# A change to a kernel

A Trainium2 kernel in raw Bass. Each change is traced through the code before it is run; then its result is given, and at the end why.

## The inputs

From the reference program:

~~~python
D_MODEL = 1024
BATCH = 1
SEQ = 512
DEPTH = 2
DEC_BATCH = 1
DEC_SEQ = 256
PAST_LEN = 128
GRID_W = 64
N_BRANCH = 3
BRANCH_WIDTH = D_MODEL // 2
ROPE_THETA = 10000.0
EPS = 1e-6
NEG = -1e30
A_QK_DIM = 64
A_V_DIM = 2 * A_QK_DIM
A_HEADS = BRANCH_WIDTH // A_V_DIM
A_QK_WIDTH = 2 * A_HEADS * A_QK_DIM
Q_BLOCK = 128
B_HEAD_DIM = 64
B_HEADS = BRANCH_WIDTH // B_HEAD_DIM
NA_KH = 8
NA_KW = 16
C_GROUPS = ((128, 1), (512, 4), (2048, 16))
C_HEAD_DIM = 128
C_HEADS_PER_GROUP = BRANCH_WIDTH // C_HEAD_DIM
C_HEADS = len(C_GROUPS) * C_HEADS_PER_GROUP
C_QKV_WIDTH = C_HEADS * C_HEAD_DIM
C_QBLOCK = 64
COL_A_Q = 0
COL_A_K = COL_A_Q + A_QK_WIDTH
COL_A_V = COL_A_K + A_QK_WIDTH
COL_B_Q = COL_A_V + BRANCH_WIDTH
COL_B_K = COL_B_Q + BRANCH_WIDTH
COL_B_V = COL_B_K + BRANCH_WIDTH
COL_C_Q = COL_B_V + BRANCH_WIDTH
COL_C_K = COL_C_Q + C_QKV_WIDTH
COL_C_V = COL_C_K + C_QKV_WIDTH
COL_Z = COL_C_V + C_QKV_WIDTH
COL_G = COL_Z + N_BRANCH * BRANCH_WIDTH
def setup_inputs(seed: int = 0) -> dict:
    key = jax.random.key(seed)
    ks = jax.random.split(key, 22)
    f32 = jnp.float32
    def nrm(k, shape, s):
        return jax.random.normal(k, shape, f32) * s
    def gain(k, shape):
        return 1.0 + 0.02 * jax.random.normal(k, shape, f32)
    return {
        'x_prompt': nrm(ks[0], (BATCH, SEQ, D_MODEL), 1.0),
        'x_sample': nrm(ks[1], (DEC_BATCH, DEC_SEQ, D_MODEL), 1.0),
        'c_prompt': nrm(ks[2], (BATCH, D_MODEL), 1.0),
        'c_sample': nrm(ks[3], (DEC_BATCH, D_MODEL), 1.0),
        'ln_g': gain(ks[4], (DEPTH, D_MODEL)),
        'w_ada': nrm(ks[5], (DEPTH, D_MODEL, 3 * D_MODEL), D_MODEL ** -0.5),
        'b_ada': nrm(ks[6], (DEPTH, 3 * D_MODEL), 0.02),
        'w_in': nrm(ks[7], (DEPTH, D_MODEL, IN_WIDTH), D_MODEL ** -0.5),
        'qn_a': gain(ks[8], (DEPTH, A_QK_DIM)),
        'kn_a': gain(ks[9], (DEPTH, A_QK_DIM)),
        'lam_q1': nrm(ks[10], (DEPTH, A_QK_DIM), 0.1),
        'lam_k1': nrm(ks[11], (DEPTH, A_QK_DIM), 0.1),
        'lam_q2': nrm(ks[12], (DEPTH, A_QK_DIM), 0.1),
        'lam_k2': nrm(ks[13], (DEPTH, A_QK_DIM), 0.1),
        'subln_a': gain(ks[14], (DEPTH, A_V_DIM)),
        'qn_b': gain(ks[15], (DEPTH, B_HEAD_DIM)),
        'kn_b': gain(ks[16], (DEPTH, B_HEAD_DIM)),
        'rpb_b': nrm(ks[17], (DEPTH, B_HEADS, 2 * NA_KH - 1, 2 * NA_KW - 1), 0.1),
        'qn_c': gain(ks[18], (DEPTH, C_HEAD_DIM)),
        'kn_c': gain(ks[19], (DEPTH, C_HEAD_DIM)),
        'w_br': nrm(ks[20], (DEPTH, N_BRANCH, BRANCH_WIDTH, D_MODEL), BRANCH_WIDTH ** -0.5),
        'w_out': nrm(ks[21], (DEPTH, D_MODEL, D_MODEL), D_MODEL ** -0.5),
    }
def setup_inputs(seed=0):
    import zlib
    import numpy as np
    out = dict(_drawn_inputs(seed))
    spreads = {}
    factors = {'ln_g': 6.128,
     'qn_a': 8.0,
     'kn_a': 8.0,
     'lam_q1': 8.0,
     'lam_k1': 8.0,
     'lam_q2': 16.746,
     'lam_k2': 4.44,
     'subln_a': 8.0,
     'qn_b': 8.0,
     'kn_b': 8.0,
     'rpb_b': 8.0,
     'qn_c': 8.0,
     'kn_c': 8.0}
    for name, (base, spread) in spreads.items():
        noise = np.random.default_rng([zlib.crc32(name.encode()), seed]).standard_normal(out[name].shape)
        drawn = base * np.exp(spread * noise) if base else spread * noise
        out[name] = __import__('jax').numpy.asarray(drawn.astype(out[name].dtype))
    for name, factor in factors.items():
        out[name] = (out[name] * factor).astype(out[name].dtype)
    return out
~~~

## The kernel

This version passes the check below. Parts that the changes do not touch are left out, as marked.

~~~python
from contextlib import ExitStack
import math
import numpy as np
import concourse.bass as bass
from concourse import mybir
F32 = mybir.dt.float32
F32R = mybir.dt.float32r
BF16 = mybir.dt.bfloat16
U16 = mybir.dt.uint16
ALU = mybir.AluOpType
ACT = mybir.ActivationFunctionType
AX = mybir.AxisListType
P = 128
D = 1024
DEPTH = 2
SEQ, DEC = 512, 256
TOK = SEQ + DEC
KC = D // P
BW = D // 2
HK = BW // P
TILES = TOK // P
# ... lines 22 to 26 left out
GROUPS = ((0, SEQ // P, SEQ), (SEQ // P, DEC // P, DEC))
COLS = ((0, SEQ), (SEQ, DEC))
HEADS = 4
# ... lines 30 to 55 left out
PLACE = {w: i for i, (_, w, _) in enumerate(PRODUCTS)}
# ... lines 57 to 80 left out
    def head(kind, h, g=0, middle=False):
# ... lines 82 to 101 left out
    for kind in MERGE_ORDER:
# ... lines 103 to 107 left out
LAYER_UNITS = [layer_units(l) for l in range(DEPTH)]
UNITS = [u for units in LAYER_UNITS for u in units]
AT = {u: n for n, u in enumerate(UNITS)}
# ... lines 111 to 136 left out
def normed_in_order(l):
    if l == 0:
        return [(half, k) for k in range(KC) for half in range(2)]
    return [(half, k) for half in range(2) for k in range(KC)]
def opened(u):
    if u[0] == "q":
        _, l, kind, h, g, t = u
# ... lines 144 to 161 left out
def narrow(a):
    return a[1] == "C" and a[3] < GROUPS[0][1]
# ... lines 164 to 174 left out
def steps():
    out = [{} for _ in range(6)]
    for n, a in enumerate(OPENED):
        if a is None:
            continue
        at = [n, n + 1, n + 2] * 2
# ... lines 181 to 187 left out
def turned_events():
    out = []
    for n, u in enumerate(UNITS):
        if n >= 3 and OPENED[n - 3] is not None and by_rows(OPENED[n - 3]):
            out.append(("y", OPENED[n - 3]))
        if n >= 2 and UNITS[n - 2][0] in "qa":
# ... lines 194 to 202 stand in the diff
        return [("q", *u[1:5], half) for half in range(2)]
    if u[0] == "a":
        return [u]
    if u[0] in "sb":
# ... lines 207 to 237 left out
    out, before = {}, 0
# ... lines 239 to 244 left out
        before = max(before + 1, free + 1, AT[LAYER_UNITS[p[1]][0]] + 8, min(free + 3, FIRST_USE[p] - 3))
# ... lines 246 to 258 left out
    def at(self, event):
        return self.sem, self.value[event]
    def inc(self, event):
        assert self.order[self.told] == event, (self.order[self.told], event)
        self.told += 1
        return self.sem, self.unit
def build(nc, x_in, c_in, w, w_gate, w_branch, w_mod, w_first, rows, cols, ada_first, rpb, ident_in, sum_in, rope_a, rope_c, mask_c, mask_s, mask_b, lam_c, y):
    ctx = ExitStack()
    with ctx:
        place = [16512]
        t_at = {}
        def sb(name, shape, dt=F32, offset=None):
            size = int(np.prod(shape[1:])) * (2 if dt == U16 else 4)
            at = place[0] if offset is None else offset
            t = nc.alloc_sbuf_tensor_at(name, shape, dt, offset=at)
            if offset is None:
                place[0] += -(-size // 32) * 32
            t_at[name] = at
            return t
        act_hi = sb("act_hi", [P, KC, TOK], F32R)
        act_lo = sb("act_lo", [P, KC, TOK], F32R)
        normed = sb("normed", [P, KC, TOK], F32, t_at["act_lo"])
        w_hi, w_lo, w_raw, w_ada = [], [], [], []
        for b in range(RING):
            w_hi.append(sb(f"w_hi{b}", [P, PIECE], F32R))
            w_lo.append(sb(f"w_lo{b}", [P, PIECE], F32R))
            w_raw.append(sb(f"w_raw{b}", [P, PIECE], F32, t_at[f"w_lo{b}"]))
            w_ada.append(sb(f"w_ada{b}", [P, KC, ADA], F32, t_at[f"w_hi{b}"]))
        merged = sb("merged", [P, KC, TOK])
        yz_hi = sb("yz_hi", [P, HK, TOK], F32R)
        yz_lo = sb("yz_lo", [P, HK, TOK], F32R)
        y_t = sb("y_t", [P, HK, TOK], F32, t_at["yz_lo"])
        for b, name in enumerate(("yz_hi", "yz_lo"), RING):
            w_hi.append(sb(f"w_hi{b}", [P, PIECE], F32R, t_at[name]))
# ... lines 293 to 298 stand in the diff
        first_at = ([t_at["w_hi2"], t_at["w_hi3"]] + [t_at["yz_hi"] + 4 * KC * 256 * i for i in range(3)]
                    + [t_at["qkv0"]])
        first_slots = (0, 1, 2, 3, 4, 5, 2, 3)
        first_bufs = [sb(f"first_ada{i}", [P, KC, 256], F32, at) for i, at in enumerate(first_at)]
        first_ada = [first_bufs[i] for i in first_slots]
# ... lines 304 to 308 left out
        assert 2 * (256 + 160) + 2048 <= 3 * TOK + 9 * P
        probs = [sb(f"probs{b}", [P, 1024]) for b in range(2)]
        sig = sb("sig", [P, 2, 512], F32, t_at["probs0"])
        prod = sb("prod", [P, 2, 512], F32, t_at["probs1"])
        first_row = sb("first_row", [P, 2, 256], F32, t_at["probs1"] + 4 * 512)
        row_lam = sb("row_lam", [P, 256], F32, t_at["probs0"])
# ... lines 315 to 320 left out
        qk = sb("qk", [P, 256])
# ... lines 322 to 350 left out
        ident = sb("ident", [P, P])
# ... lines 352 to 390 left out
        ps_score = pt("ps_score", 2)
        ps_pt = pt("ps_pt", 2)
        ps_pv = pt("ps_pv", 1)
        ps_tr = pt("ps_tr", 1)
        def sem(name):
            return ctx.enter_context(nc.semaphore(name))
        def tally(name, events, unit=1):
            return Tally(sem(name), events, unit)
# ... lines 399 to 405 left out
        items = [u for u in UNITS if u[0] == "q"]
# ... lines 407 to 429 left out
        y_kept = [tally(f"y_kept{b}", [(l, p) for l in layers for p in range(b, 2 * KC, 3)], unit=16) for b in range(3)]
# ... lines 431 to 450 left out
        xn_ready = tally("xn_ready", [(l, *c) for l in layers for c in normed_in_order(l)])
        hi_ready = tally("hi_ready", [(l, *c) for l in layers for c in normed_in_order(l)])
        lo_ready = tally("lo_ready", [(l, *c) for l in layers for c in normed_in_order(l)])
# ... lines 454 to 460 left out
        sq_ready = tally("sq_ready", items)
        ssq_ready = tally("ssq_ready", [u for u in items if not heads_first(u)])
        ln_ready = tally("ln_ready", items)
        rstd_ready = tally("rstd_ready", items)
        cos_done = tally("cos_done", roped)
        sin_done = tally("sin_done", roped)
        rope_done = tally("rope_done", roped)
        newton_step = tally("newton_step", [(u, n) for u in items for n in range(3)])
# ... lines 469 to 474 stand in the diff
        ntop_ready = tally("ntop_ready", ATT)
        exp_ready = tally("exp_ready", ATT)
        rden_ready = tally("rden_ready", ATT)
        mix_ready = tally("mix_ready", [a for a in ATT if a[1] == "A"])
        weight_ready = tally("weight_ready", [a for a in ATT if not narrow(a)])
# ... lines 480 to 482 left out
        v_moved = tally("v_moved", [(l, h, t) for l in layers for h in range(HEADS) for t in range(4)], unit=16 * 5)
# ... lines 484 to 538 left out
        ROPE = dict(A=(cos_a, 32), C=(cos_c, 64))
        def slot_of(kind, half, k):
            return (k + 1) % KC if half == 0 and kind in "AB" else k
        def move_views(a, spare, n):
            src = a[:, n, 0:SEQ].rearrange("p (x r k) -> p r k x", r=4, k=8) if n < KC else spare
# ... lines 544 to 547 left out
        def out_views(k, dst):
            prompt = merged[:, k, 0:SEQ].rearrange("p (r k x) -> p r k x", r=4, k=8)
            return ((dst[:, 0:SEQ].rearrange("p (x r k) -> p r k x", r=4, k=8), prompt),
                    (dst[:, SEQ:TOK], merged[:, k, SEQ:TOK]))
        def bank_of(u):
            return (AT[u] % 2) * 512
        def made(u, c0, c1):
            bank = bank_of(u)
            return dict(proj=ps_proj, score=ps_score, turned=ps_pt)[bank_key(u)[0]][:, bank + c0:bank + c1]
        def tile_of(kind, h, g, part, t):
            if kind == "C" and g == 2:
                return own_v[:, t % 5, :] if part == 2 else own_qk[:, t % 2, part, :]
            if kind == "B" and h >= 2 and part == 2 and t == 0:
                return own_v[:, h - 1, :]
            b = 2 if kind == "C" and g == 1 else h % 2
            return qkv[b][:, part, t * P:(t + 1) * P]
# ... lines 564 to 572 stand in the diff
            if second(a):
                return probs[0][:, 512 * (n // 2) + 256 + n % 2 * P:512 * (n // 2) + 256 + (n % 2 + 1) * P]
            return probs_t[:, n * P:(n + 1) * P]
        def near_blocks(t):
            return (t, t + 1) if t < 3 else (0, 3)
        def bias_part(t):
            return 0 if t < 3 else t - 2
        def blocks(kind, t):
            g0, n, keys = GROUPS[group_of(t)]
            if kind == "A":
                return [(b * P, 0, g0 + b, slice(0, P)) for b in range(n)]
            if kind == "B":
                tiles = near_blocks(t) if t < 4 else (4, 5)
                return [(m * 512 + b * P, 0, vt, slice(64 * m, 64 * m + 64))
                        for m in range(2) for b, vt in enumerate(tiles)]
            return ([(b * P, 0, g0 + b, slice(0, P)) for b in range(2)]
                    + [(256 + (g - 1) * P, g, t, slice(0, P)) for g in (1, 2)])
        def near(n):
            first = AT[LAYER_UNITS[UNITS[n][1]][0]]
# ... lines 592 to 596 left out
        def _(sp):
            rel_base = RPB_ALL - (RPB_PAD + 7 * 31 + 15)
            def load_biases(l, h):
                if h == 0:
                    sp.wait_ge(*xn_ready.at((l, 1, KC - 1)))
                else:
                    sp.wait_ge(*bias_ready.at((l, h - 1, 3)))
                for m in range(2):
                    src = rpb[l, 2 * h + m]
                    sp.dma_start(rel_p[:, m, :], bass.AP(src.tensor, src.offset + (rel_base + 8 - RP),
                                                         [[1, 16], [31, 8], [1, RP]])).then_inc(rel_p_in.sem, 16)
                for m in range(2):
                    src = rpb[l, 2 * h + m]
# ... lines 610 to 613 left out
            def move_values(l, h, t):
                sp.wait_ge(*act_read.at(("q", l, "C", h, 0, t)))
                if h == 0:
                    sp.wait_ge(*pv_ready.at((l, "B", 2, 3)))
# ... lines 618 to 621 left out
            def load_first(k):
                if first_slots[k] in first_slots[:k]:
                    sp.wait_ge(*first_done.at(first_slots.index(first_slots[k])))
                sp.dma_start(first_ada[k][:], w_first[k]).then_inc(first_in[k], 16)
            for k in range(KC):
                sp.dma_start(merged[:, k, :], x_in[:, k, :]).then_inc(x_loaded[k], 16)
            for dst, src in ((ada_b, ada_first), (sums, sum_in)):
                sp.dma_start(dst[:], src).then_inc(first_small_in, 16)
# ... lines 630 to 650 left out
            def load_branch(g):
# ... lines 652 to 656 left out
                sp.dma_start(wb_raw[b][:], w_branch[ALL_GROUPS.index(g)]).then_inc(*wb_in[b].inc(g))
            def load_back(l, kind):
                sp.wait_ge(*proj_ready.at(("b", l, MERGE_ORDER[MERGE_ORDER.index(kind) - 1], SUPER - 1, 3)))
# ... lines 660 to 673 left out
            for p in PIECES:
# ... lines 675 to 684 left out
                if p == PIECES[2]:
                    for k in range(3, KC - 2):
                        load_first(k)
                    for dst, src in ((ident, ident_in), (cos_a, rope_a)):
                        sp.dma_start(dst[:], src).then_inc(consts_in, 16)
# ... lines 690 to 695 left out
                if p == PIECES[4]:
                    for dst, src in ((mb_bits, mask_b), (cos_c, rope_c), (mc_bits, mask_c), (ms_bits, mask_s)):
                        sp.dma_start(dst[:], src).then_inc(later_in, 16)
# ... lines 699 to 716 left out
        def _(pool):
# ... lines 718 to 720 left out
            def biases(l, h):
                for part, last in enumerate((2, 3, 4, 5)):
# ... lines 723 to 726 left out
                    if h > 0:
                        pool.wait_ge(*masked.at((l, "B", h - 1, last)))
# ... lines 729 to 750 left out
        def _(pe):
# ... lines 752 to 758 left out
            def claim(u):
                before = BEFORE_IN_BANK[u]
                if bank_key(u)[0] == "score" and u[1] > 0:
                    pe.wait_ge(*ntop_ready.at((u[1] - 1, "C", HEADS - 1, TILES - 1)))
# ... lines 763 to 862 left out
            def mean_squares(l, half):
                c0, n = COLS[half]
                pe.wait_ge(*sq_added.at((l, last_square(l, half))))
                pe.matmul(ps_pt[:, half * 512:half * 512 + n], ones[:], sq_sum[half][:], start=True, stop=True
                          ).then_inc(*ms_ready.inc((l, half)))
            def scores(a):
                l, kind, h, t = a
                g0, n, _ = GROUPS[group_of(t)]
# ... lines 871 to 876 stand in the diff
                    before = ATT[ATT_AT[a] - 1]
                    pe.wait_ge(*(exp_ready if before[1] == "A" else ntop_ready).at(before))
                if narrow(a):
                    v = qkv[h % 2][:, 1, :]
                    for g in range(3):
                        c0, m = (0, keys) if g == 0 else (keys + (g - 1) * P, P)
                        for i in range(4):
                            k = tile_of("C", h, g, 1, t)
                            if g == 0:
                                k = bass.AP(v.tensor, v.offset + 32 * i,
                                            [v.ap[0], [32 * ((i + 1) % 4 - i), 2], [P, 4], [1, 32]])
                            op = pe.matmul(ps_score[32 * i:32 * i + 32, c0:c0 + m],
                                           tile_of("C", h, g, 0, t)[:, 32 * i:32 * i + 32], k, start=True, stop=True)
                elif kind == "C":
                    for g in range(3):
                        lo, m = (0, keys) if g == 0 else (keys + (g - 1) * P, P)
# ... lines 893 to 907 stand in the diff
                pe.wait_ge(*(exp_ready if narrow(a) else weight_ready).at(a))
                if a[1:] == ("A", 0, 0):
                    pe.wait_ge(*dve_read.at(("q", a[0], "A", 0, 0, TILES - 1)))
                if ATT_AT[a] and not second(a):
                    pe.wait_ge(*pt_act.at(ATT[ATT_AT[a] - 1]))
                for n, (c0, *_rest) in enumerate(blocks(kind, t)):
                    op = pe.transpose(crossed_probs(a)[:, n * P:(n + 1) * P], probs[ATT_AT[a] % 2][:, c0:c0 + P], ident[:])
                op.then_inc(*pt_ready.inc(a))
            def values(a):
# ... lines 917 to 922 left out
                if narrow(a):
                    pe.wait_ge(*v_moved.at((l, h, 3)))
                    for n in range(4):
                        _, g, vt, vc = blk[n]
# ... lines 927 to 933 left out
                if kind == "B":
                    for n in range(2):
                        for m in range(2):
                            _, g, vt, vc = blk[2 * m + n]
# ... lines 938 to 941 left out
                else:
                    for n, (_, g, vt, vc) in enumerate(blk):
# ... lines 944 to 947 left out
            def turn_y(a):
                if TURNED_BEFORE[("y", a)]:
                    pe.wait_ge(*turned_out.at(TURNED_BEFORE[("y", a)]))
                pe.wait_ge(*y_ready.at(a))
                pe.transpose(turned_y(a), y_tok[:], ident[:]).then_inc(*turned_t.inc(("y", a)))
            def turn_unit(u):
# ... lines 954 to 963 stand in the diff
                                       start=True, stop=True)
                op.then_inc(*turned_t.inc(("t", u)))
            pe.wait_ge(ones_set, 3)
            pe.wait_ge(c_ready, 1)
# ... lines 968 to 970 left out
            for n, u in enumerate(UNITS):
                l = u[1]
                a0, a1, a2, a3, u1, u2, u3 = near(n)
                at = n - AT[LAYER_UNITS[l][0]]
# ... lines 975 to 1010 left out
                if u[0] == "q":
                    _, _, kind, h, g, t = u
# ... lines 1013 to 1066 left out
        def _(act):
# ... lines 1068 to 1072 left out
            def high_part(p):
                b, n, c0 = SLOT_OF[p], WIDTH[p[0]], 0
                act.wait_ge(*w_in[b].at(p))
                if p == PIECES[0]:
                    c0 = 384
                    act.activation(w_hi[b][:, 0:c0], w_raw[b][:, 0:c0], ACT.Copy).then_inc(begin_hi_ready, 1)
                act.activation(w_hi[b][:, c0:n], w_raw[b][:, c0:n], ACT.Copy).then_inc(*w_hi_ready.inc(p))
            def squares(l, n):
# ... lines 1081 to 1085 left out
                act.activation(dst, merged[:, f, c0:c0 + m], ACT.Square).then_inc(*sq_all.inc((l, n)))
# ... lines 1087 to 1089 left out
            def copy_first(k):
# ... lines 1091 to 1093 left out
                act.activation(first_row[:, k % 2, :], ps_pv[:, k % 2 * 256:k % 2 * 256 + 256],
                               ACT.Copy).then_inc(*first_copied.inc(k))
# ... lines 1096 to 1103 left out
            def normed_high(l, half, k):
                c0, n = COLS[half]
                at = slot_of("A", half, k)
                act.wait_ge(*xn_ready.at((l, half, k)))
# ... lines 1108 to 1137 left out
                        high_part(PIECES[k - 3])
            def move_high(l, n):
                act.wait_ge(*proj_ready.at(("q", l, "B", 3, 0, 3)))
                if n > 0:
                    act.wait_ge(*hi_moved.at((l, n - 1)))
                dst, src = move_views(act_hi, yz_hi[:, 0, 0:SEQ], n)
                act.activation(dst, src, ACT.Copy).then_inc(*hi_moved.inc((l, n)))
            def turn_out(u):
# ... lines 1146 to 1173 stand in the diff
                    act.activation(mod_new[:, u[2] % 2, :], ps_tr[:, 0:6], ACT.Copy).then_inc(*turned_out.inc(("t", u)))
            def turn_out_y(a):
                l, kind, h, t = a
                act.wait_ge(*turned_t.at(("y", a)))
                if kind == "C":
                    may_store(l, "B")
                dst, src = y_t[:, h, t * P:(t + 1) * P], turned_y(a)
                if kind == "A" and t < 4:
                    v = y_t[:, h, :]
                    dst = bass.AP(v.tensor, v.offset + 4 * t, [v.ap[0], [1, 4], [P, 4], [16, 8]])
                    src = src.rearrange("p (x r k) -> p x r k", x=4, r=4)
                act.activation(dst, src, ACT.Copy,
                               scale=sub_gain[:] if kind == "A" else 1.0).then_inc(*turned_out.inc(("y", a)))
            def may_store(l, kind):
                act.wait_ge(*park_done.at((l, kind)))
            def park(l, kind):
                act.wait_ge(*yz_ready.at(("z", l, kind, 7)))
                act.dma_start(parked[len(PARKED) * l + PARKED.index(kind)], y_t[:]).then_inc(*park_done.inc((l, kind)))
            def take_y(a):
# ... lines 1193 to 1203 left out
                else:
                    act.activation(y_t[:, h, t * P:(t + 1) * P], ps_pv[:, c1:c1 + P], ACT.Copy).then_inc(*y_out.inc(a))
            def take(u):
                bank = bank_of(u)
                act.wait_ge(*proj_ready.at(u))
                if u[0] == "q":
                    _, _, kind, h, g, t = u
                    if heads_first(u):
                        segs = SEGS[kind]
                        d = 256 // segs
                        if items.index(u) >= 2:
                            act.wait_ge(*newton_step.at((items[items.index(u) - 2], 2)))
# ... lines 1216 to 1221 left out
                    if kind == "B" and h >= 2 and t > 0 or (kind, h, g) == ("C", 0, 0) and t >= 4:
                        act.wait_ge(*pv_ready.at((l, "B", h - 2 if kind == "B" else 2, 3 if t < 4 else 5)))
                    dst = v_new[:, t, :] if kind == "C" and g == 0 and t < 4 else tile_of(kind, h, g, 2, t)
                    act.activation(dst, made(u, 256, 384), ACT.Copy).then_inc(*act_read.inc(u))
                elif u[0] == "a":
                    act.activation(mod_row[:, u[2] % 2, :], ps_proj[:, bank:bank + ADA], ACT.Copy).then_inc(*act_read.inc(u))
# ... lines 1228 to 1244 left out
            def copy_probs(a):
# ... lines 1246 to 1249 left out
                if second(a):
                    by_head = [v.rearrange("p (m k) -> p m k", m=2) for v in (probs[0][:], crossed_probs(a))]
                    act.activation(by_head[0][:, :, 256:512], by_head[1], ACT.Copy).then_inc(*pt_act.inc(a))
                else:
                    act.activation(probs_t[:, 0:n], ps_pt[:, 0:n], ACT.Copy).then_inc(*pt_act.inc(a))
            def exps(a):
                kind, t = a[1], a[3]
                n = ATT_AT[a]
                keys = keys_of(kind, t)
# ... lines 1259 to 1264 left out
                else:
                    for m in range(2):
                        dst = pr[:, 512 * m:512 * m + keys]
                        src = ps_score[:, 512 * m:512 * m + keys] if kind == "A" else dst
# ... lines 1269 to 1288 left out
            def load_old(l, p):
                f, half = OUTPUTS[p]
                c0, m = COLS[half]
                if l > 0:
                    act.wait_ge(*y_kept[p % 3].at((l - 1, p)))
# ... lines 1294 to 1312 left out
            def sigmoid(u):
# ... lines 1314 to 1316 left out
                buf = sig_of[block_]
                if block_ == (0, 0):
# ... lines 1319 to 1323 left out
                    src = sum_bank(u)
                else:
                    act.wait_ge(*summed.at((g, {(0, 1): "C12", (1, 1): "C22", (1, 0): "C21"}[block_])))
                    src = buf[:]
                act.activation(buf[:], src, ACT.Sigmoid).then_inc(*gated.inc((g, block_)))
            def s_high(g, c):
# ... lines 1330 to 1333 left out
                act.activation(s_hi[i][:], s_raw[i][:], ACT.Copy).then_inc(*s_hi_ready.inc((g, c)))
            def branch_high(g):
                b = parity(g)
                act.wait_ge(*wb_in[b].at(g))
                act.activation(wb_hi[b][:], wb_raw[b][:], ACT.Copy).then_inc(*wb_hi_ready.inc(g))
            def mix_high(l, m):
# ... lines 1340 to 1342 left out
                else:
                    act.wait_ge(*pv_ready.at((l, "C", HEADS - 1, TILES - 1)))
                act.activation(mixed(m, 0), mix_raw[:, MIXES.index(m)], ACT.Copy).then_inc(*mix_hi_ready.inc((l, m)))
            def back_high(l, kind, k):
                if k % 2 == 0:
                    act.wait_ge(*back_in[k // 2].at((l, kind)))
                act.activation(yz_hi[:, k, :], y_t[:, k, :], ACT.Copy).then_inc(*back_hi.inc((l, kind, k)))
# ... lines 1350 to 1358 left out
            def finish_output(u):
# ... lines 1360 to 1365 left out
                act.dma_start(y[:, f, c0:c0 + m], merged[:, f, c0:c0 + m]).then_inc(*y_kept[p % 3].inc((l, p)))
# ... lines 1367 to 1376 left out
            for n, u in enumerate(UNITS):
                l = u[1]
                a0, a1, a2, a3, u1, u2, u3 = near(n)
# ... lines 1380 to 1457 left out
            for p in range(2 * KC - 3, 2 * KC):
                act.wait_ge(*y_kept[p % 3].at((DEPTH - 1, p)))
        @block.vector
        def _(dve):
# ... lines 1462 to 1489 left out
            def prepare_lambda(l):
# ... lines 1491 to 1501 left out
                dve.tensor_tensor(lam[:, 3:4], lam[:, 2:3], lamrow[:, 0:1], ALU.subtract).then_inc(*lam_ready.inc(l))
# ... lines 1503 to 1531 left out
            def normed_chunk(l, half, k):
# ... lines 1533 to 1535 left out
                dve.scalar_tensor_tensor(out=normed[:, slot_of("A", half, k), c0:c0 + n],
                                         in0=merged[:, k, c0:c0 + n],
                                         scalar=gain[:, k, half:half + 1], in1=rstd_all[:, c0:c0 + n],
                                         op0=ALU.mult, op1=ALU.mult).then_inc(*xn_ready.inc((l, half, k)))
            def normed_low(l, half, k):
# ... lines 1541 to 1543 left out
                dve.scalar_tensor_tensor(out=act_lo[:, at, c0:c0 + n], in0=normed[:, at, c0:c0 + n],
                                         scalar=mod[:, k, half:half + 1],
                                         in1=act_hi[:, at, c0:c0 + n].bitcast(F32), op0=ALU.add,
                                         op1=ALU.subtract).then_inc(*lo_ready.inc((l, half, k)))
# ... lines 1548 to 1589 left out
            def item_begin(u):
                _, _, kind, h, g, t = u
# ... lines 1592 to 1599 left out
                if u != items[0]:
                    dve.wait_ge(*qk_ready.at(items[items.index(u) - 1]))
# ... lines 1602 to 1614 left out
            def item_end(u):
                _, _, kind, h, g, t = u
# ... lines 1617 to 1636 left out
                src = turned if kind in ROPE else gained
                r = bass.AP(y3.tensor, y3.offset, [y3.ap[0], [1, segs], [0, d]])
                if u != items[0]:
                    dve.wait_ge(*turned_t.at(("t", items[items.index(u) - 1])))
# ... lines 1641 to 1646 left out
            def tops(a):
# ... lines 1648 to 1650 left out
                keys = keys_of(kind, t)
# ... lines 1652 to 1656 left out
                dve.wait_ge(*score_ready.at(mate(a)))
# ... lines 1658 to 1687 left out
                src = tp[:, 1:2] if kind == "C" else tp
                dst = ntop[:, n % 4, 0:1] if kind == "C" else ntop[:, n % 4, :]
                dve.tensor_scalar(dst, src, -1.0, None, ALU.mult).then_inc(*ntop_ready.inc(a))
            def divisors(a):
                l, kind, h, t = a
                i = ATT_AT[a]
                keys = keys_of(kind, t)
# ... lines 1695 to 1714 left out
            def scale_y(a):
# ... lines 1716 to 1719 left out
                if narrow(a):
# ... lines 1721 to 1728 left out
            def modulate(u):
                _, l, e = u
                s0 = 3 * e if l == 0 else FIRST + 3 * e
                n = 2 * min(3, 24 - s0)
# ... lines 1733 to 1738 stand in the diff
                c0, m = COLS[i % 2]
                dve.wait_ge(*act_read.at(u))
                if i >= 2:
                    dve.wait_ge(*(yz_lo_ready if u[2] == "C" else yz_ready).at((*u[:3], i - 2)))
                dve.tensor_tensor(prod[:, i % 2, 0:m], ps_proj[:, bank:bank + m], sig[:, i % 2, 0:m], ALU.mult
                                  ).then_inc(*dve_read.inc(u))
                last = (u[1], u[2], i // 2, 3 if i % 2 == 0 else 5)
                if by_rows(last):
                    dve.wait_ge(*turned_out.at(("y", last)))
                else:
                    dve.wait_ge(*y_out.at(last))
# ... lines 1750 to 1756 left out
            def gated_low(u):
# ... lines 1758 to 1760 left out
                dve.tensor_tensor(yz_lo[:, i // 2, c0:c0 + m], prod[:, i % 2, 0:m],
                                  yz_hi[:, i // 2, c0:c0 + m].bitcast(F32), ALU.subtract).then_inc(*yz_lo_ready.inc(u))
            def move_low(l, n):
                dve.wait_ge(*proj_ready.at(("q", l, "B", 3, 0, 3)))
                if n > 0:
                    dve.wait_ge(*lo_moved.at((l, n - 1)))
                dst, src = move_views(act_lo, yz_hi[:, 1, 0:SEQ], n)
                dve.tensor_copy(dst, src).then_inc(*lo_moved.inc((l, n)))
# ... lines 1769 to 1811 left out
            def combine(g, c):
# ... lines 1813 to 1817 left out
                if c == "T1":
                    dve.wait_ge(*quarter_in["W12"].at(g))
                    dve.wait_ge(*quarter_in["W11"].at(g))
                    first, second_ = w12, s_raw[PLACE["W11"]]
                if c == "T2":
                    dve.wait_ge(*quarter_in["W22"].at(g))
                    dve.wait_ge(*combo_ready.at((g, "T1")))
                    first, second_ = s_raw[PLACE["W22"]], s_raw[PLACE["T1"]]
                if c == "T3":
                    first, second_ = s_raw[PLACE["W22"]], w12
                if c == "T4":
                    dve.wait_ge(*quarter_in["W21"].at(g))
                    dve.wait_ge(*combo_ready.at((g, "T2")))
                    first, second_ = s_raw[PLACE["W21"]], s_raw[PLACE["T2"]]
                dve.tensor_tensor(s_raw[PLACE[c]][:], first[:], second_[:], ALU.subtract
                                  ).then_inc(*combo_ready.inc((g, c)))
            def s_low(g, c):
# ... lines 1835 to 1839 left out
                dve.tensor_tensor(s_lo[i][:], s_raw[i][:], s_hi[i][:].bitcast(F32), ALU.subtract
                                  ).then_inc(*s_lo_ready.inc((g, c)))
            def branch_low(g):
                b = parity(g)
                dve.wait_ge(*wb_hi_ready.at(g))
                dve.tensor_tensor(wb_lo[b][:], wb_raw[b][:], wb_hi[b][:].bitcast(F32), ALU.subtract
                                  ).then_inc(*wb_lo_ready.inc(g))
            def mix_piece(l, n, k):
                hi = {x: quadrant(act_hi, x).bitcast(F32)[:, k, :] for x in ("11", "12", "21", "22")}
                lo = {x: quadrant(act_lo, x).bitcast(F32)[:, k, :] for x in ("11", "12", "21", "22")}
                s1, s2, s3, s4 = (mix_raw[:, i, k, :] for i in range(4))
                out, a, b, op = ((s1, hi["21"], hi["22"], ALU.add), (s2, lo["21"], lo["22"], ALU.add), (s1, s1, s2, ALU.add),
                                 (s3, hi["11"], hi["21"], ALU.subtract), (s4, lo["11"], lo["21"], ALU.subtract),
                                 (s3, s3, s4, ALU.add), (s2, s1, hi["11"], ALU.subtract), (s2, s2, lo["11"], ALU.subtract),
                                 (s4, hi["12"], s2, ALU.subtract), (s4, s4, lo["12"], ALU.add))[n]
# ... lines 1855 to 1860 stand in the diff
                        for p in range(2 * KC - 3, 2 * KC):
                            dve.wait_ge(*y_kept[p % 3].at((l - 1, p)))
                dve.tensor_tensor(out, a, b, op).then_inc(*mix_step.inc((l, n, k)))
            def mix_low(l, m):
                dve.wait_ge(*mix_hi_ready.at((l, m)))
                dve.tensor_tensor(mixed(m, 1), mix_raw[:, MIXES.index(m)], mixed(m, 0).bitcast(F32), ALU.subtract
                                  ).then_inc(*mix_lo_ready.inc((l, m)))
            def back_low_part(l, kind, k):
                dve.wait_ge(*back_hi.at((l, kind, k)))
                dve.tensor_tensor(yz_lo[:, k, :], y_t[:, k, :], yz_hi[:, k, :].bitcast(F32), ALU.subtract
                                  ).then_inc(*back_lo.inc((l, kind, k)))
            def out_low(l, k):
                dve.wait_ge(*out_hi_ready.at((l, k)))
                for (dst, src), (hi, _) in zip(out_views(k, out_part(k, 1)), out_views(k, out_part(k, 0))):
                    op = dve.tensor_tensor(dst, src, hi.bitcast(F32), ALU.subtract)
# ... lines 1876 to 1904 left out
            def begin_low_part():
                b, n = SLOT_OF[PIECES[0]], 384
                dve.wait_ge(begin_hi_ready, 1)
                dve.tensor_tensor(w_lo[b][:, 0:n], w_raw[b][:, 0:n], w_hi[b][:, 0:n].bitcast(F32),
                                  ALU.subtract).then_inc(begin_lo_ready, 1)
            def low_columns(p, c0, c1):
                b = SLOT_OF[p]
                dve.wait_ge(*w_hi_ready.at(p))
                return dve.tensor_tensor(w_lo[b][:, c0:c1], w_raw[b][:, c0:c1], w_hi[b][:, c0:c1].bitcast(F32),
                                         ALU.subtract)
# ... lines 1915 to 1918 left out
            for n, u in enumerate(UNITS):
                l = u[1]
                a0, a1, a2, a3, u1, u2, u3 = near(n)
# ... lines 1922 to 1925 left out
                if u == ("q", 0, "B", 0, 0, 0):
                    dve.wait_ge(later_in, 16 * 4)
                if u == ("q", l, "C", 0, 0, 0):
                    for i in MOVES[u[2:]]:
# ... lines 1930 to 1935 stand in the diff
                if u1 is not None and u1[0] == "q":
                    item_begin(u1)
                if u1 is not None and u1[0] == "z":
                    gate(u1)
                if u2 is not None and u2[0] == "z" and u2[2] == "C":
                    gated_low(u2)
                if u1 is not None and u1[0] == "s":
                    add_up(u1)
                if u1 is not None and u1[0] == "b":
                    merge(u1)
                if u[0] in "sb":
# ... lines 1947 to 1949 left out
                    if group_before(g) is None:
# ... lines 1951 to 2017 left out
def _masks():
# ... lines 2019 to 2031 left out
    _, sample = _order()
# ... lines 2033 to 2041 left out
def _strip(m, c0, n=P):
    k = m.shape[0] // P
    return m[:, c0:c0 + n].reshape(k, P, n).transpose(1, 0, 2)
def _ada_groups(w_ada):
# ... lines 2046 to 2051 left out
    first = np.stack([np.concatenate([_strip(w_ada[0], f * P) for f in (k, KC + k)], axis=2) for k in range(KC)])
# ... lines 2053 to 2063 left out
def _weights(w_in, w_br, w_out):
    q0 = dict(A=0, B=1536, C=3072)
    z0, g0 = 7680, 9216
    w = np.zeros((len(STORED), P, PIECE), np.float32)
    for p, at in STORED.items():
        l = p[1]
        if p[0] == "q":
            _, _, kind, h, g, half = p
# ... lines 2072 to 2081 left out
    for n, (l, kind, j) in enumerate(ALL_GROUPS):
# ... lines 2083 to 2129 left out
~~~

## The check

Each version is built for the chip and then run in the instruction-level simulator with its race detector on. The run must end, and the outputs must be finite and agree with the reference within bounds. A version can fail by a data race, a semaphore race, a deadlock, NaN or inf, wrong values, a read of memory that it has not written, or a refusal by the build. The simulator fills memory that was never written with NaN and refuses most reads of bytes that still belong to an earlier tile.

## Change 1, to the kernel above

~~~diff
--- before.py
+++ after.py
@@ -194,9 +194,9 @@
             out.append(("t", UNITS[n - 2]))
     return out
 TURNED = turned_events()
-def turned_in_narrow(e):
-    return e[0] == "y" and narrow(e[1])
-TURNED_BEFORE = {e: next((b for b in reversed(TURNED[:n]) if turned_in_narrow(b) == turned_in_narrow(e)), None)
+def turned_beside(e):
+    return e[0] == "y"
+TURNED_BEFORE = {e: next((b for b in reversed(TURNED[:n]) if turned_beside(b) == turned_beside(e)), None)
                  for n, e in enumerate(TURNED)}
 def pieces_of(u):
     if u[0] == "q":
@@ -293,6 +293,8 @@
             w_lo.append(sb(f"w_lo{b}", [P, PIECE], F32R, t_at[name] + 4 * PIECE))
             w_raw.append(sb(f"w_raw{b}", [P, PIECE], F32, t_at[name] + 4 * PIECE))
         qkv = [sb(f"qkv{b}", [P, 3, TOK]) for b in range(3)]
+        qkv_hi = [sb(f"qkv_hi{b}", [P, 3, TOK], F32R, t_at[f"qkv{b}"]) for b in range(2)]
+        qk_lo = [sb(f"qk_lo{b}", [P, 2, TOK], F32R, t_at["merged"] + 4 * 2 * TOK * b) for b in range(2)]
         own_qk = sb("own_qk", [P, 2, 2, P])
         own_v = sb("own_v", [P, 5, P])
         slot0, slot1, slot2 = (t_at[f"qkv{b}"] for b in range(3))
@@ -469,6 +471,7 @@
         qk_ready = tally("qk_ready", items)
         turned_t = tally("turned_t", TURNED)
         turned_out = tally("turned_out", TURNED)
+        turned_low = tally("turned_low", [u for u in items if u[2] in "AB"])
         score_ready = tally("score_ready", ATT)
         masked = tally("masked", [a for a in ATT if a[1] != "A"])
         top_ready = tally("top_ready", [a for a in ATT if a[1] != "B"])
@@ -564,9 +567,16 @@
         def keys_of(kind, t):
             return 256 if kind in "BC" else GROUPS[group_of(t)][2]
         def turned_y(a):
-            return ps_pt[:, 512:512 + P] if narrow(a) else ps_tr[:, 0:P]
+            return ps_pt[:, 512:512 + P]
         def score_at(a, m):
             return 512 * m + (256 if second(a) else 0)
+        def turned_qk(u):
+            c0 = 256 * (items.index(u) % 2)
+            return ps_tr[:, c0:c0 + 256]
+        def query_places(h, t, buf):
+            first, step = (((t - 1) * P + 64, P - 64) if t in (1, 2) else (3 * P, -3 * P) if t == 0 else (2 * P + 64, P))
+            v = buf[:, 0, :]
+            return bass.AP(v.tensor, v.offset + first, [v.ap[0], [step, 2], [1, 64]])
         def crossed_probs(a):
             return ps_pt[:, 512:1024] if second(a) else ps_pt[:, 0:512]
         def probs_block(a, n):
@@ -871,6 +881,8 @@
                 keys = keys_of(kind, t)
                 last = ("q", l, kind, h, 2, t) if kind == "C" else ("q", l, kind, h, 0, g0 + n - 1)
                 pe.wait_ge(*turned_out.at(("t", last)))
+                if kind in "AB":
+                    pe.wait_ge(*turned_low.at(last))
                 if (kind, h, t) == ("A", 0, 0):
                     pe.wait_ge(*dve_read.at(("q", l, "A", 0, 0, JOINT - 1)))
                 if ATT_AT[a] and not second(a):
@@ -893,15 +905,17 @@
                         kk = qkv[h % 2][:, 1, g0 * P:g0 * P + keys] if g == 0 else tile_of("C", h, g, 1, t)
                         op = pe.matmul(ps_score[:, lo:lo + m], tile_of("C", h, g, 0, t), kk, start=True, stop=True)
                 else:
-                    for m in range(2):
-                        rows_ = slice(64 * m, 64 * m + 64)
-                        q, k = qkv[h % 2][rows_, 0, t * P:(t + 1) * P], qkv[h % 2][rows_, 1, g0 * P:g0 * P + keys]
-                        if kind == "B" and t < 4:
-                            v = qkv[h % 2][rows_, 1, :]
-                            b0, b1 = near_blocks(t)
-                            k = bass.AP(v.tensor, v.offset + b0 * P, [v.ap[0], [(b1 - b0) * P, 2], [1, P]])
-                        c0 = score_at(a, m)
-                        op = pe.matmul(ps_score[:, c0:c0 + keys], q, k, start=True, stop=True)
+                    for n, (qp, kp) in enumerate(((0, 0), (0, 1), (1, 0))):
+                        for m in range(2):
+                            rows_ = slice(64 * m, 64 * m + 64)
+                            q = (qkv_hi, qk_lo)[qp][h % 2][rows_, 0, t * P:(t + 1) * P]
+                            k = (qkv_hi, qk_lo)[kp][h % 2][rows_, 1, g0 * P:g0 * P + keys]
+                            if kind == "B" and t < 4:
+                                v = (qkv_hi, qk_lo)[kp][h % 2][rows_, 1, :]
+                                b0, b1 = near_blocks(t)
+                                k = bass.AP(v.tensor, v.offset + b0 * P, [v.ap[0], [(b1 - b0) * P, 2], [1, P]])
+                            c0 = score_at(a, m)
+                            op = pe.matmul(ps_score[:, c0:c0 + keys], q, k, start=n == 0, stop=n == 2)
                 op.then_inc(*score_ready.inc(a))
             def turn_probs(a):
                 kind, t = a[1], a[3]
@@ -954,10 +968,17 @@
                 if TURNED_BEFORE[("t", u)]:
                     pe.wait_ge(*turned_out.at(TURNED_BEFORE[("t", u)]))
                 if u[0] == "q":
+                    n = items.index(u)
+                    if n >= 2 and items[n - 2][2] in "AB":
+                        pe.wait_ge(*turned_low.at(items[n - 2]))
                     pe.wait_ge(*qk_ready.at(u))
-                    pe.transpose(ps_tr[:, 0:P], qk[:, 0:P], ident[:])
-                    op = pe.transpose(ps_tr[:, P:2 * P], qk[:, P:2 * P], ident[:])
+                    pe.transpose(turned_qk(u)[:, 0:P], qk[:, 0:P], ident[:])
+                    op = pe.transpose(turned_qk(u)[:, P:2 * P], qk[:, P:2 * P], ident[:])
                 else:
+                    n = max(n for n, i in enumerate(items) if AT[i] < AT[u])
+                    for i in items[max(n - 1, 0):n + 1]:
+                        if i[2] in "AB" and ("t", i) in TURNED[:TURNED.index(("t", u))]:
+                            pe.wait_ge(*turned_low.at(i))
                     pe.wait_ge(*act_read.at(u))
                     for s in range(3):
                         op = pe.matmul(ps_tr[:, 2 * s:2 * s + 2], mod_row[:, u[2] % 2, s * P:(s + 1) * P], sums[:],
@@ -1146,28 +1167,26 @@
                 act.wait_ge(*turned_t.at(("t", u)))
                 if u[0] == "q":
                     _, _, kind, h, g, t = u
-                    if kind == "C" and g == 2:
+                    src = turned_qk(u).rearrange("p (a b) -> p a b", a=2)
+                    if kind in "AB":
+                        dst = qkv_hi[h % 2][:, 0:2, t * P:(t + 1) * P]
+                    elif g == 2:
                         dst = own_qk[:, t % 2, :, :]
                     else:
-                        dst = qkv[2 if kind == "C" and g == 1 else h % 2][:, 0:2, t * P:(t + 1) * P]
+                        dst = qkv[2 if g == 1 else h % 2][:, 0:2, t * P:(t + 1) * P]
                     if kind == "C" and g == 0 and t < 4:
                         v = qkv[h % 2][:, 0, t * P:(t + 1) * P]
-                        src = ps_tr[:, 0:256].rearrange("p (a b) -> p a b", a=2)
                         act.activation(bass.AP(v.tensor, v.offset, [v.ap[0], [TOK + 16, 2], [1, 112]]), src[:, :, 0:112],
                                        ACT.Copy)
                         act.activation(bass.AP(v.tensor, v.offset + 112, [v.ap[0], [TOK - 112, 2], [1, 16]]),
                                        src[:, :, 112:P], ACT.Copy).then_inc(*turned_out.inc(("t", u)))
                         return
                     if kind == "B" and t < 4:
-                        first, step = (((t - 1) * P + 64, P - 64) if t in (1, 2) else (3 * P, -3 * P) if t == 0
-                                       else (2 * P + 64, P))
-                        v = qkv[h % 2][:, 0, :]
-                        act.activation(bass.AP(v.tensor, v.offset + first, [v.ap[0], [step, 2], [1, 64]]),
-                                       ps_tr[:, 0:P].rearrange("p (g j) -> p g j", g=2), ACT.Copy)
-                        act.activation(dst[:, 1, :], ps_tr[:, P:2 * P], ACT.Copy).then_inc(*turned_out.inc(("t", u)))
+                        act.activation(query_places(h, t, qkv_hi[h % 2]), src[:, 0, :].rearrange("p (g j) -> p g j", g=2),
+                                       ACT.Copy)
+                        act.activation(dst[:, 1, :], src[:, 1, :], ACT.Copy).then_inc(*turned_out.inc(("t", u)))
                         return
-                    act.activation(dst, ps_tr[:, 0:256].rearrange("p (a b) -> p a b", a=2),
-                                   ACT.Copy).then_inc(*turned_out.inc(("t", u)))
+                    act.activation(dst, src, ACT.Copy).then_inc(*turned_out.inc(("t", u)))
                 else:
                     if u[2] >= 2:
                         act.wait_ge(*mod_summed.at((*u[:2], u[2] - 2)))
@@ -1733,6 +1752,21 @@
                 dve.wait_ge(*turned_out.at(("t", u)))
                 dve.tensor_tensor(mod[:].rearrange("p f g -> p (f g)")[:, 2 * s0:2 * s0 + n], mod_new[:, e % 2, 0:n],
                                   col[:, COL_ADA + 2 * s0:COL_ADA + 2 * s0 + n], ALU.add).then_inc(*mod_summed.inc(u))
+            def turn_low(u):
+                _, l, kind, h, _, t = u
+                if l > 0 and (kind, h, t) == ("A", 0, 0):
+                    for p in range(2 * KC - 3, 2 * KC):
+                        dve.wait_ge(*y_kept[p % 3].at((l - 1, p)))
+                dve.wait_ge(*turned_out.at(("t", u)))
+                src = turned_qk(u).rearrange("p (a b) -> p a b", a=2)
+                hi, lo = (b[h % 2][:, 0:2, t * P:(t + 1) * P] for b in (qkv_hi, qk_lo))
+                if kind == "B" and t < 4:
+                    dve.tensor_tensor(query_places(h, t, qk_lo[h % 2]), src[:, 0, :].rearrange("p (g j) -> p g j", g=2),
+                                      query_places(h, t, qkv_hi[h % 2]).bitcast(F32), ALU.subtract)
+                    dve.tensor_tensor(lo[:, 1, :], src[:, 1, :], hi[:, 1, :].bitcast(F32), ALU.subtract
+                                      ).then_inc(*turned_low.inc(u))
+                    return
+                dve.tensor_tensor(lo, src, hi.bitcast(F32), ALU.subtract).then_inc(*turned_low.inc(u))
             def gate(u):
                 i = u[3]
                 bank = bank_of(u)
@@ -1855,6 +1889,7 @@
                 if n > 0:
                     dve.wait_ge(*mix_step.at((l, n - 1, k)))
                 elif k == 0:
+                    dve.wait_ge(*score_ready.at((l, "B", HEADS - 1, TILES - 1)))
                     dve.wait_ge(*hi_moved.at((l, KC)))
                     dve.wait_ge(*lo_moved.at((l, KC)))
                     if l > 0:
@@ -1930,6 +1965,8 @@
                         move_low(l, i)
                 if u3 is not None and u3[0] == "a":
                     modulate(u3)
+                if u3 is not None and u3[0] == "q" and u3[2] in "AB":
+                    turn_low(u3)
                 first_tops = TILES <= n - AT[LAYER_UNITS[l][0]] <= TILES + 1
                 if first_tops and a0 is not None:
                     tops(a0)
~~~

### Trace

1. The diff, hunk by hunk.
- `TURNED_BEFORE`: two chains, all "y" events and all "t" events, instead of narrow and the rest.
- New names `qkv_hi` (F32R over `qkv0`, `qkv1`) and `qk_lo` (F32R over `merged`, 2 x 6144 bytes per partition).
- New tally `turned_low` over A and B items.
- `turned_y` always `ps_pt[:, 512:640]`; `turned_qk(u)` is columns 0:256 or 256:512 of `ps_tr`; `query_places` is the permuted B query view.
- `scores`: a wait on `turned_low`; three F32R products per map instead of one fp32 product.
- `turn_unit`: waits on `turned_low`; transposes go to `turned_qk(u)`.
- `turn_out`: ACT reads `turned_qk(u)` and writes `qkv_hi` for A and B.
- `turn_low`: DVE reads `turned_qk(u)` in PSUM and `qkv_hi`, and writes `qk_lo`.
- `mix_piece`: one more wait, on the last B score.
- The DVE loop: `turn_low(u3)` for A and B.

2. Space and aliases. `merged` is 8*768*4 = 24576 bytes per partition. `qk_lo` takes offsets 0 to 12288, the first four chunks, so it is inside. `qkv_hi` has the shape of `qkv`, so columns coincide. Nothing grows.

3. Is `merged` free when `turn_low` first writes? In layer 0 its readers include the ACT squares and `normed_chunk` on DVE. The half sums pass through `sq_added`, `mean_squares` and `rstd_all` before `normed_chunk` makes the data that the projections use, and item (A,0,0) is projected from that data. The squares and `normed_chunk` are therefore past. In layer 1 the output DMAs also read `merged`; `for p in range(2 * KC - 3, 2 * KC): dve.wait_ge(*y_kept[p % 3].at((l - 1, p)))` names p = 13, 14, 15, the last event of each of the three tallies. This closes.

4. Are all bytes of `qk_lo` written before `scores` reads them? For B: t=0 gives first 384, step -384, so columns 384:448 and 0:64. t=1 gives 64:128 and 128:192. t=2 gives 192:256 and 256:320. t=3 gives first 320, step 128: 320:384 and 448:512. All 512 query columns are covered once. Tiles 4 and 5 and all keys go in order. `scores` waits for `turned_low.at(last)` with last t = g0 + n - 1, that is 3 or 5, and DVE raises that tally in item order. No gap.

5. Operands of the new instructions. `turn_low` has one PSUM tensor input and one SBUF input; the Trainium skill (PSUM page) allows VectorE at most one tensor from PSUM. The output is 4 bytes wide in SBUF. The PE operands are F32R views written by ACT or DVE through F32R names. q is [64, 128], k is [64, 512] or [64, 256], and one output is at most 512 fp32 columns. Legal by these rules.

6. Do the interleaved accumulation groups break each other? The order is m=0, m=1 for each of (hi,hi), (hi,lo), (lo,hi). `score_at` puts m=0 in bank 0 and m=1 in bank 1 of `ps_score`, so each `start` clears only its own bank. A second item's `start` clears bits over the first's columns, but the first group has ended and its data stay. The dropped lo*lo term is second order in the rounding. No fault here.

7. The synchronisation of `ps_tr`. `pt("ps_tr", 1)` gives one bank. `turned_qk` uses columns 0:256 for even items and 256:512 for odd ones: two halves of the same 2 KiB bank, over all 128 partitions. In the printed lines the old readers were on ACT only; now DVE also reads it:
`dve.tensor_tensor(lo, src, hi.bitcast(F32), ALU.subtract)`.
Can PE write item i while DVE reads item i-1? PE, in `turn_unit` of item i, waits for:
- `turned_out` of the event before, which is ACT's read of item i-1;
- `turned_low.at(items[n - 2])`, which is DVE's read of item i-2;
- `qk_ready.at(u)`.
The first two do not cover DVE's read of item i-1. Only `qk_ready` could.

8. Does `qk_ready(i)` come after `turn_low(i-1)` in DVE's queue? For consecutive q units in slot n, u1 is UNITS[n-1], u2 UNITS[n-2] and u3 UNITS[n-3]. DVE runs `turn_low(u3)`, then possibly `tops(a0)`, then `item_begin(u1)`. `item_begin(u1)` holds `dve.wait_ge(*qk_ready.at(items[items.index(u) - 1]))`, that is `qk_ready(u2)`. DVE itself produces q and k in `item_end`. If `item_end(u2)` came after that wait, the queue would block itself. Between `turn_low(u3)` and `item_begin(u1)` only `tops` stands. So `item_end(u2)` is issued before `turn_low(u3)`, and `qk_ready(u2)` says nothing about `turn_low(u3)`.

9. First trip with numbers. Items A,0 t=0 (index 0, columns 0:256) and t=1 (index 1, columns 256:512). PE transposes t=0, ACT copies it and raises `turned_out(("t", t=0))`. Two instructions wait on that same event: DVE's `turn_low(t=0)`, which reads 0:256, and PE's `turn_unit(t=1)`, which writes 256:512. For index 1 the test `n >= 2` is false, so PE has no `turned_low` wait. `qk_ready(t=1)` already lies ahead of `turn_low(t=0)` in DVE's queue. Nothing printed orders the two.
A middle trip, index 3: PE waits `turned_low(1)`, while DVE may be in `turn_low` of index 2 at columns 0:256 and PE writes 256:512. Same pair. Could a wait in `scores` rescue it? `scores` waits for `turned_low(last)`, with last at t=3 for the prompt, so nothing in head 0 of A can wait on the low part of t=0 before t=1 is turned in the printed waits.

10. Does disjointness of columns make this safe? The Trainium skill (PSUM page) says that TensorE writing and VectorE reading one bank and quadrant at once raises `PSUM_COLLISION`, also at disjoint columns, and that the guard goes by bank and quadrant, not by address. Both accesses cover all four quadrants.

11. A second pair on the bank: ACT's `turn_out(i)` waits only on `turned_t(i)` in the printed lines, so it can read one half while DVE is still in `turn_low(i-1)`. The page counts reads against reads as collisions too. The "a" branch is different: it waits for `turned_low` of the last two turned items, so both halves are drained before the mod transposes.

12. `turned_y` for A now shares bank 1 of `ps_pt` with `crossed_probs` of a second item. `turn_probs` has no `turned_out` wait and skips `pt_act` for second items, so the last A output against the first second item is open to question. `second`, `by_rows` and the slot placement are left out; this is not decided.

13. `mix_piece` waits for `score_ready` of (B, 3, 5), the last reader of `qk_lo` on PE. That side closes. No cycle appears from the new waits: `turn_unit` waits for an item two back, whose `turn_low` sits in an earlier DVE slot.

14. Weighing. The values, coverage and aliases of the split products hold. The unordered PE write and DVE read in the single bank of `ps_tr` occur from the first A items on and are released by the same semaphore value. ACT against DVE on that bank comes next, and the `ps_pt` question is only possible. The forecast is a PSUM bank conflict reported as a data race; the remaining doubt is whether left-out PE waits happen to order the first pair.

Verdict before the run: it fails with a data race (chance of passing: 17 in 100).

### Result

The version failed with a data race.

~~~text
PsumBankConflict: PSUM bank conflict (core 0): PE WRITE(ps_tr) and the earlier DVE READ(ps_tr) both use PSUM bank 7, partitions 0-31, and nothing orders them: the earlier instruction is DVE instruction #101 and engine PE is only synchronized with DVE instructions through #100.
Prior Instruction I-23708 : DVE TensorTensor wait:S[turned_out]>=1 out=[dt.float32r@qk_lo0_83_set:[[1536, 128], [768, 2], [1, 128]]] in=[dt.float32@ps_tr_set:[[512, 128], [1, 256]], dt.float32@qkv_hi0_81_set:[[2304, 128], [768, 2], [1, 128]]] op=AluOpType.subtract  update:S[turned_low]++1
Current Instruction I-1423 :  PE Matmult wait:S[qk_ready]>=2 out=[dt.float32@ps_tr_set+256:[[512, 128], [1, 128]]] in=[dt.float32@ident_171_set:[[128, 128], [1, 128]], dt.float32@qk_114_set:[[256, 128], [1, 128]]] start_tensor_calc=True stop_tensor_calc=True is_transpose=True tile_size=(128, 128) tile_position=(0, 0) 
~~~

## Trying a fix

Step 9 found it: DVE #101 is `turn_low` of item 0, released by `turned_out` >= 1; PE's transpose at `ps_tr`+256 is item 1, and `qk_ready` >= 2 covers only #100. PE must wait for the preceding item's low part, which also cures step 11's ACT read.

~~~diff
--- before.py
+++ after.py
@@ -970,6 +970,6 @@
                 if u[0] == "q":
                     n = items.index(u)
-                    if n >= 2 and items[n - 2][2] in "AB":
-                        pe.wait_ge(*turned_low.at(items[n - 2]))
+                    if n >= 1 and items[n - 1][2] in "AB":
+                        pe.wait_ge(*turned_low.at(items[n - 1]))
                     pe.wait_ge(*qk_ready.at(u))
                     pe.transpose(turned_qk(u)[:, 0:P], qk[:, 0:P], ident[:])
~~~

PE now waits for the previous item's DVE read before writing bank 7, and ACT's read follows through `turned_t`. The low part needs only `turned_out`, already awaited by PE, and in layer 1 the output DMAs, so a cycle is unlikely. Older items follow by DVE order. The main risk is the question of step 12: A outputs in the second bank of `ps_pt` beside `crossed_probs` of a second item, whose order rests on left-out lines. Chance of passing: 62 in 100.

The patched version passed the check.

The run confirms that a wait for the item just before orders the reported pair, and no other fault appeared; the patched version was not run on a chip. The patch cures the fault. It gives up the overlap of one item's transpose with the low part of the item before, so the alternating halves of `turned_qk` no longer gain one. The "a" branch already waits for both items, and the printed code shows no other place to mend. The try names only the waits inside `turn_low`; the low part also needs everything ahead of it in DVE's queue, partly in left-out lines, and that no deadlock came of this is shown by the run.

## Why change 1 failed

The rule that decides the case comes from the message and from the Trainium skill's PSUM page: PSUM is guarded by bank and quadrant, not by address. Before the change ACT was the only reader of `ps_tr` in the printed lines, so the `TURNED_BEFORE` wait on `turned_out` covered the read of the event before.

The page measures a TensorE write against a VectorE read as a collision even at disjoint columns, with wrong reads, so a chip would be harmed when the two overlap. Both are released by the same event; the overlap on a chip was not run.

The trace in hindsight. The forecast before the run was right. Steps 7 to 10 decided it, and they hold: the waits in `turn_unit`, DVE's queue order, and one bank for both halves.

Step 3 is weakly argued: tile 0 needs no half 1 columns. In layer 0 the order of `normed_in_order` still puts all of half 1 but its last chunk before the last chunk of half 0, and the one left over reads chunk 7 of `merged`, which lies outside `qk_lo`. In layer 1 all of half 1 comes after half 0, and the step does not treat it; there the `normed_chunk` reads and `turn_low` are both on DVE, and the waits that order them are partly in left-out lines. Step 8 rests on an inferred place for `item_end`, which the "through #100" supports.

Step 11's pair of ACT and DVE was not reported by itself. In the patched version it is ordered through PE: `turned_t` of an item comes after the wait for `turned_low` of the item before. Step 12's `ps_pt` doubt concerned lines that the patched version keeps, and the run reported no conflict there; the printed lines do not show which waits give that order.

To carry over. When a change gives a PSUM bank a second reader on another engine, check that accesses of different engines to the same bank and quadrant are ordered, reads against reads included. Alternating columns inside the bank does not help: the next TensorE write must come after every reader of the previous item, not only after the reader of the same columns.
